# A change to a kernel

A Trainium2 kernel in raw Bass. Each change is traced through the code before it is run; then its result is given, and at the end why.

## The inputs

From the reference program:

~~~python
D_MODEL = 1024
BATCH = 1
SEQ = 1024
DEPTH = 1
DEC_BATCH = 8
DEC_SEQ = 1
PAST_LEN = 1024
PAGE_SIZE = 128
MIX_WIDTH = D_MODEL
HEAD_DIM = 64
CONV_A_WIDTH = MIX_WIDTH // 4
CONV_A_KERNEL = 31
H_DELTA = (3 * MIX_WIDTH) // (8 * HEAD_DIM)
H_FOX = (3 * MIX_WIDTH) // (8 * HEAD_DIM)
DELTA_WIDTH = H_DELTA * HEAD_DIM
FOX_WIDTH = H_FOX * HEAD_DIM
SHORT_CONV = 4
DELTA_CHUNK = 64
Q_BLOCK = 128
FORGET_BIAS_INIT = 2.0
D_FF = ((-(-8 * D_MODEL // 3) + 255) // 256) * 256
SPLITS = [
    CONV_A_WIDTH,
    2 * CONV_A_WIDTH,
    2 * CONV_A_WIDTH + 3 * DELTA_WIDTH,
    2 * CONV_A_WIDTH + 4 * DELTA_WIDTH,
    2 * CONV_A_WIDTH + 4 * DELTA_WIDTH + H_DELTA,
    2 * CONV_A_WIDTH + 4 * DELTA_WIDTH + 2 * H_DELTA,
    2 * CONV_A_WIDTH + 4 * DELTA_WIDTH + 2 * H_DELTA + 3 * FOX_WIDTH,
]
N_IN = SPLITS[-1] + H_FOX
kernel_name = 'hymba_conformer_gdn_fox_step'
~~~

The reference program's inputs, by name, type and shape:

~~~text
x_prompt: float32 [1, 1024, 1024]
x_sample: float32 [8, 1, 1024]
cache_k: float32 [1, 80, 128, 6, 64]
cache_v: float32 [1, 80, 128, 6, 64]
cache_logf: float32 [1, 80, 128, 6]
page_table: int32 [8, 8]
state_conv_a: float32 [1, 8, 30, 256]
state_conv_b: float32 [1, 8, 3, 1152]
state_delta: float32 [1, 8, 6, 64, 64]
w_in: float32 [1, 1024, 3218]
conv_a_w: float32 [1, 31, 256]
conv_a_b: float32 [1, 256]
ln_a_g: float32 [1, 256]
ln_a_b: float32 [1, 256]
conv_b_w: float32 [1, 4, 1152]
a_log: float32 [1, 6]
dt_bias: float32 [1, 6]
norm_b_g: float32 [1, 64]
f_bias: float32 [1, 6]
w_out: float32 [1, 1024, 1024]
g_pre_mix: float32 [1, 1024]
g_post_mix: float32 [1, 1024]
g_pre_ffn: float32 [1, 1024]
g_post_ffn: float32 [1, 1024]
w_gate: float32 [1, 1024, 2816]
w_up: float32 [1, 1024, 2816]
w_down: float32 [1, 2816, 1024]
~~~

## The kernel

This version passes the check below. Parts that the changes do not touch are left out, as marked.

~~~python
from contextlib import ExitStack
import concourse.bass as bass
import numpy as np
from concourse import mybir
F32 = mybir.dt.float32
F32R = mybir.dt.float32r
I32 = mybir.dt.int32
ALU = mybir.AluOpType
ACT = mybir.ActivationFunctionType
AX_X = mybir.AxisListType.X
P = 128
D = 1024
SEQ = 1024
NS = 8
T = SEQ + NS
KD = D // P
NG = 3
TG = T // NG
# ... lines 19 to 23 left out
DW = H * HD
CA = 256
KA = 31
KB = 4
DFF = 2816
NF = DFF // P
# ... lines 30 to 33 left out
COL_BETA = 2 * CA + 4 * DW
COL_QC = COL_BETA + 2 * H
COL_VC = COL_QC + 2 * DW
N_IN = COL_VC + DW + H
NV = DW + 3 * H
FIRST_TILES = COL_BETA // P
QC_TILES = 2 * DW // P
NPROJ = FIRST_TILES + QC_TILES
T_A, T_GATE, T_QB, T_KB, T_VB, T_Z, T_QC, T_KC = 0, 2, 4, 7, 10, 13, 16, 19
# ... lines 43 to 46 left out
G_PRE_MIX, G_POST_MIX, G_PRE_FFN, G_POST_FFN, CONV_A_B, LN_G, LN_B, CONV_A_W = 0, 8, 16, 24, 32, 34, 36, 38
# ... lines 48 to 52 left out
O_VTOK = O_CONST + 16640
O_PROJ = O_VTOK + 9 * NV * 4 + 24
O_H = O_PROJ + NPROJ * T * 4
O_W = O_H + 2 * KD * T * 4
O_END = 229344
COLS = KD * T * 4
# ... lines 59 to 66 left out
class Phase(ExitStack):
    def __init__(self, nc):
        super().__init__()
        self.nc, self.own = nc, []
# ... lines 71 to 75 left out
def semaphores(nc, ctx, *names):
    got = [nc.alloc_semaphore(n) for n in names]
    ctx.own.extend(got)
    return got
def constants(nc, m):
    off = O_CONST
# ... lines 82 to 92 left out
    m.ones = put("ones", [P, P])
# ... lines 94 to 99 left out
    m.cols_a = put("cols_a", [P, N_COLS_A])
# ... lines 101 to 108 left out
    at = nc.alloc_sbuf_tensor_at
# ... lines 110 to 114 left out
    off = O_FOX + 3 * NS * NPAGE * H * 4 + 288
# ... lines 116 to 140 left out
def load_and_transpose(nc, m):
    with Phase(nc) as ctx:
# ... lines 143 to 147 left out
        ps = ctx.enter_context(nc.psum_tensor("ps_xT", [P, 2, KD, P], F32))
        ps_cols = ctx.enter_context(nc.psum_tensor("ps_cols", [P, 512], F32))
        const_in, params_in, cols_done, x_turned, x_copied_even, x_spilled = semaphores(
            nc, ctx, "const_in", "params_in", "cols_done", "x_turned", "x_copied_even", "x_spilled")
        x_in = semaphores(nc, ctx, *[f"x_in{n}" for n in range(4)])
        cols_turned, x_copied_odd = semaphores(nc, ctx, "cols_turned", "x_copied_odd")
        x_copied = (x_copied_even, x_copied_odd)
        tiles = NC + 1
        with nc.Block() as block:
            @block.sync
            def _(sp):
                sp.dma_start(m.ident[:], m.tables[0]).then_inc(const_in, 16)
                for n in range(tiles):
                    if n >= 4:
                        sp.wait_ge(x_turned, n - 3)
                    if n < NC:
                        sp.dma_start(x_rows[:, n % 4], m.x_prompt[0, n * P:(n + 1) * P]).then_inc(x_in[n % 4], 16)
                    else:
                        sp.dma_start(x_rows[0:NS, n % 4], m.x_sample[:, 0]).then_inc(x_in[n % 4], 16)
                sp.wait_ge(x_copied_even, (tiles + 1) // 2)
                sp.wait_ge(x_copied_odd, tiles // 2)
                sp.dma_start(m.xT_dram, m.xT[:]).then_inc(x_spilled, 16)
                sp.wait_ge(x_spilled, 16)
            @block.scalar
            def _(act):
# ... lines 173 to 192 left out
                for n in range(1, tiles, 2):
                    act.wait_ge(x_turned, n + 1)
                    act.copy(m.xT[:, :, n * P:n * P + P], ps[:, 1]).then_inc(x_copied_odd, 1)
            @block.tensor
            def _(pe):
                pe.wait_ge(const_in, 10 * 16)
                for n in range(tiles):
                    rows = P if n < NC else NS
                    pe.wait_ge(x_in[n % 4], 16 * (n // 4 + 1))
                    if n >= 2:
                        pe.wait_ge(x_copied[n % 2], n // 2)
                    for k in range(KD):
                        last = pe.transpose(ps[:, n % 2, k, 0:rows], x_rows[0:rows, n % 4, k * P:(k + 1) * P],
                                            m.ident[0:rows, 0:rows])
                    last.then_inc(x_turned, 1)
                pe.wait_ge(params_in, 15 * 16)
                pe.transpose(ps_cols[:, 0:N_COLS_A], rows_a[:], m.ident[0:N_COLS_A, 0:N_COLS_A])
                pe.transpose(ps_cols[:, P:P + N_COLS_B], rows_b[:], m.ident[0:N_COLS_B, 0:N_COLS_B]).then_inc(
                    cols_turned, 1)
            @block.vector
            def _(dve):
                for n in range(0, tiles, 2):
                    w = P if n < NC else NS
                    dve.wait_ge(x_turned, n + 1)
                    dve.tensor_copy(m.xT[:, :, n * P:n * P + w], ps[:, 0, :, 0:w]).then_inc(x_copied_even, 1)
                for c, v in enumerate((RMS_EPS, LN_EPS, 1.0)):
                    dve.memset(m.eps[:, c:c + 1], v).then_inc(cols_done, 1)
                dve.wait_ge(cols_turned, 1)
                dve.tensor_copy(m.cols_a[:], ps_cols[:, 0:N_COLS_A]).then_inc(cols_done, 1)
                dve.tensor_copy(m.cols_b[:], ps_cols[:, P:P + N_COLS_B]).then_inc(cols_done, 1)
class Chain:
    def __init__(self, eng, sem):
        self.eng, self.sem, self.n = eng, sem, 0
# ... lines 226 to 242 left out
        last = pe.matmul(ps[:, g, t:t + TT], inv[:, c:c + 1].to_broadcast([TT, P]), m.ident[0:TT, 0:TT], start=True, stop=True)
    return last
def rms_norm(nc, m, tag, src, g, hi, lo, tmp_at):
    with Phase(nc) as ctx:
# ... lines 247 to 249 left out
        ps = ctx.enter_context(nc.psum_tensor(f"{tag}_ps", [P, NG, 512], F32))
        squared, summed, with_eps, rooted, inverted, spread, scaled, hi_done, lo_done, chain = semaphores(
            nc, ctx, *[f"{tag}_{n}" for n in ("squared", "summed", "with_eps", "rooted", "inverted", "spread",
                                              "scaled", "hi_done", "lo_done", "chain")])
        with nc.Block() as block:
            @block.scalar
            def _(act):
                for k in range(KD):
                    if k >= 2:
                        act.wait_ge(summed, k - 1)
                    act.activation(sq[:, k % 2], src[:, k], ACT.Square).then_inc(squared, 1)
                root(act, small, with_eps).then_inc(rooted, 1)
                for k in range(KD):
                    act.wait_ge(scaled, k + 1)
                    act.copy(hi[:, k], sq[:, k % 2]).then_inc(hi_done, 1)
            @block.tensor
            def _(pe):
                for k in range(KD):
                    pe.wait_ge(squared, k + 1)
                    for c in range(NT):
                        last = pe.matmul(ps_sum[:, c:c + 1], sq[:, k % 2, c * TT:(c + 1) * TT], m.ones[:, 0:1],
                                         start=(k == 0 and c == 0), stop=(k == KD - 1), skip_group_check=True)
                    last.then_inc(summed, 1)
                pe.wait_ge(inverted, 1)
                spread_tokens(pe, m, ps, small[:, 1]).then_inc(spread, 1)
            @block.vector
            def _(dve):
                step = Chain(dve, chain)
                dve.wait_ge(summed, KD)
                dve.tensor_scalar(small[:, 0], ps_sum[:, 0:NT], 1.0 / D, RMS_EPS, ALU.mult, ALU.add).then_inc(
# ... lines 280 to 282 left out
                def scale(k):
                    if k >= 2:
                        dve.wait_ge(lo_done, k - 1)
                    dve.scalar_tensor_tensor(
                        out=sq[:, k % 2].rearrange("p (g t) -> p g t", g=NG),
                        in0=src[:, k].rearrange("p (g t) -> p g t", g=NG), scalar=m.cols_a[:, g + k:g + k + 1],
                        in1=ps[:, :, 0:TG], op0=ALU.mult, op1=ALU.mult).then_inc(scaled, 1)
                scale(0)
                for k in range(KD):
                    if k + 1 < KD:
                        scale(k + 1)
                    dve.wait_ge(hi_done, k + 1)
                    dve.tensor_tensor(lo[:, k], sq[:, k % 2], hi[:, k].bitcast(F32), ALU.subtract).then_inc(lo_done, 1)
class WeightRing:
    def __init__(self, nc, ctx, tag, off):
        at = nc.alloc_sbuf_tensor_at
# ... lines 299 to 305 stand in the diff
        w_hi, w_lo_2_ahead, multiplied_2_ahead, copied_2_ahead = semaphores(
# ... lines 307 to 313 stand in the diff
                    with sp.Fori(0, tiles // 2) as i:
                        for s in range(2):
                            sp.wait_ge(w_lo_2_ahead, i * 2 + (t0 + s + 1))
                            sp.dma_start(ring.raw[s][:], w.rearrange("(k p) n -> p k n", p=P)[
# ... lines 318 to 359 stand in the diff
        raw = at("wv_raw", [P, KD, NV], F32, offset=O_PROJ)
        w_hi = at("wv_hi", [P, KD, NV], F32R, offset=O_PROJ + KD * NV * 4)
        w_lo = at("wv_lo", [P, KD, NV], F32R, offset=O_PROJ + 2 * KD * NV * 4)
        ps = ctx.enter_context(nc.psum_tensor("ps_rows", [P, 4, 512], F32))
        w_in, hi_cut, lo_cut, multiplied, copied = semaphores(
            nc, ctx, "wv_in", "wv_hi_cut", "wv_lo_cut", "rows_multiplied", "rows_copied")
        w = m.w_in[0].rearrange("(k p) n -> p k n", p=P)
        cleared, = semaphores(nc, ctx, "rows_cleared")
        with nc.Block() as block:
            @block.gpsimd
            def _(pool):
                pool.memset(m.vtok[:, NC], 0.0).then_inc(cleared, 1)
            @block.sync
            def _(sp):
                for k in range(KD):
                    sp.dma_start(raw[:, k, 0:DW + H], w[:, k, COL_VC:N_IN]).then_inc(w_in, 16)
                sp.dma_start(raw[:, :, DW + H:NV], w[:, :, COL_BETA:COL_QC]).then_inc(w_in, 16)
            @block.scalar
            def _(act):
                act.wait_ge(w_in, 16 * (KD + 1))
                for k in range(KD):
                    act.copy(w_hi[:, k], raw[:, k]).then_inc(hi_cut, 1)
            @block.vector
            def _(dve):
                for k in range(KD):
                    dve.wait_ge(hi_cut, k + 1)
                    dve.tensor_tensor(w_lo[:, k], raw[:, k], w_hi[:, k].bitcast(F32), ALU.subtract).then_inc(lo_cut, 1)
                for c in range(NC + 1):
                    rows = P if c < NC else NS
                    dve.wait_ge(multiplied, c + 1)
                    if c == NC:
                        dve.wait_ge(cleared, 1)
                    dve.tensor_copy(m.vtok[0:rows, c], ps[0:rows, c % 4, 0:NV]).then_inc(copied, 1)
            @block.tensor
            def _(pe):
                for c in range(NC + 1):
                    rows = P if c < NC else NS
                    if c >= 4:
                        pe.wait_ge(copied, c - 3)
                    for k in range(KD):
                        if c == 0:
                            pe.wait_ge(lo_cut, k + 1)
                        for n, (a, b) in enumerate(((hi, w_hi), (lo, w_hi), (hi, w_lo))):
                            last = pe.matmul(ps[0:rows, c % 4, 0:NV], a[:, k, c * P:c * P + rows], b[:, k],
                                             start=(k == 0 and n == 0), stop=(k == KD - 1 and n == 2))
                    last.then_inc(multiplied, 1)
def convolve(nc, m):
# ... lines 407 to 414 stand in the diff
        sb_rows = at("cv_sb_rows", [NS * (KB - 1), 3 * DW], F32, offset=off + 2048)
        sa = at("cv_sa", [P, 2, NS, KA - 1], F32, offset=off + 6656)
        sb = at("cv_sb", [P, 9, NS, KB - 1], F32, offset=off + 8576)
        tap_a = at("cv_tap_a", [P, NS, KA - 1], F32, offset=off + 9440)
        part = at("cv_part", [P, NS], F32, offset=off + 10400)
        part_b = at("cv_part_b", [P, 9 * NS], F32, offset=off + 10432)
        tap_b = at("cv_tap_b", [P, 9, NS, KB - 1], F32, offset=off + 21344)
        a_rows = at("cv_a_rows", [KA - 1 + NS, CA], F32, offset=off + 10720)
        b_rows = at("cv_b_rows", [KB - 1 + NS, 3 * DW], F32, offset=off + 11744)
        k_rows = at("cv_k_rows", [P, 2, DW], F32, offset=off + 16384)
# ... lines 425 to 444 stand in the diff
        w_b = lambda j, tap, n=1: m.cols_b[:, 9 * tap + j:9 * (tap + n - 1) + j + 1:9]
        y_a = m.yT[:, 0:2]
        with nc.Block() as block:
            @block.sync
            def _(sp):
                for e in range(2):
                    sp.dma_start(sa_rows[:, e], m.state_conv_a[0, e * 4:(e + 1) * 4].rearrange(
                        "b w c -> (b w) c")).then_inc(states_in, 16)
                sp.dma_start(sb_rows[:], m.state_conv_b[0].rearrange("b w c -> (b w) c")).then_inc(states_in, 16)
                sp.dma_start(m.o_conv_a_s[0, :, 0:KA - 2], m.state_conv_a[0, :, 1:KA - 1]).then_inc(stored, 16)
                sp.dma_start(m.o_conv_b_s[0, :, 0:KB - 2], m.state_conv_b[0, :, 1:KB - 1]).then_inc(stored, 16)
                sp.wait_ge(b_rows_done, 1)
                sp.dma_start(m.o_conv_b_p[0, 0], b_rows[0:KB - 1]).then_inc(stored, 16)
                sp.dma_start(m.o_conv_b_s[0, :, KB - 2], b_rows[KB - 1:KB - 1 + NS]).then_inc(stored, 16)
                sp.wait_ge(a_rows_done, 1)
                sp.dma_start(m.o_conv_a_p[0, 0], a_rows[0:KA - 1]).then_inc(stored, 16)
                sp.dma_start(m.o_conv_a_s[0, :, KA - 2], a_rows[KA - 1:KA - 1 + NS]).then_inc(stored, 16)
# ... lines 462 to 475 left out
                sp.wait_ge(stored, 16 * 8)
            @block.tensor
            def _(pe):
                for j in range(9):
                    last = pe.transpose(ps_rows[0:11, j // 3, j % 3 * P:j % 3 * P + P],
                                        m.proj[:, T_QB + j, SEQ - KB + 1:T], m.ident[:])
                last.then_inc(b_turned, 1)
                pe.wait_ge(states_in, 48)
                for e in range(2):
                    for j in range(2):
                        pe.transpose(ps_state[:, 0, (2 * j + e) * 120:(2 * j + e + 1) * 120],
                                     sa_rows[:, e, j * P:(j + 1) * P], m.ident[0:120, 0:120])
                for j in range(9):
# ... lines 489 to 495 stand in the diff
                for c in range(NC + 1):
                    rows = P if c < NC else NS
                    if c >= 2:
                        pe.wait_ge(k_copied, c - 1)
                    for j in range(PAIRS):
                        last = pe.transpose(ps_k[0:rows, c % 2, j * P:(j + 1) * P],
                                            m.proj[:, T_KC + j, c * P:c * P + rows], m.ident[:])
# ... lines 503 to 512 left out
                for c in range(NT):
                    g, t = divmod(c * TT, TG)
                    last = pe.transpose(ps_rows[0:2 * H, g, t:t + TT], small[:, 1, c * 2 * H:(c + 1) * 2 * H],
                                        m.ident[0:TT, 0:TT])
                last.then_inc(b_inv_turned, 1)
                pe.wait_ge(b_inv_copied, 1)
                for j in range(6):
                    if j >= 1:
                        pe.wait_ge(b_normed, j)
                    for g in range(NG):
# ... lines 523 to 533 stand in the diff
                    pe.wait_ge(a_squared, j + 1)
                    for c in range(NT):
                        last = pe.matmul(ps_k[0:TT, 1, c:c + 1], acc[:, j, c * TT:(c + 1) * TT], m.ones[:, 0:1],
                                         start=(j == 0 and c == 0), stop=(j == 1), skip_group_check=True)
                last.then_inc(a_summed, 1)
                pe.wait_ge(a_inverted, 1)
                spread_tokens(pe, m, ps_rows, small_a[:, 1]).then_inc(a_spread, 1)
# ... lines 541 to 547 stand in the diff
                last.then_inc(b_rows_done, 1)
# ... lines 549 to 556 stand in the diff
                    rows = P if c < NC else NS
                    act.wait_ge(k_turned, c + 1)
                    if c >= 2:
                        act.wait_ge(k_stored[c % 2], 16 * (c // 2))
                    act.copy(k_rows[0:rows, c % 2], ps_k[0:rows, c % 2, 0:DW]).then_inc(k_copied, 1)
                for j in range(3):
                    act.activation(m.proj[:, T_Z + j], m.proj[:, T_Z + j], ACT.Silu).then_inc(z_silu, 1)
                with act.Fori(0, 3) as i:
                    for s in range(3):
                        act.wait_ge(b_conv, i * 15 + 5 * (s + 1))
                        act.activation(m.proj[:, bass.ds(i * 3 + (T_QB + s), 1), :].rearrange("p a t -> p (a t)"),
                                       acc[:, s], ACT.Silu).then_inc(b_silu_3_ahead, 1)
                for j in range(6):
# ... lines 570 to 573 left out
                    act.activation(acc[:, j % 3], m.proj[:, T_QB + j], ACT.Square).then_inc(b_squared, 1)
# ... lines 575 to 577 left out
                act.copy(grouped(acc[0:2 * H, 0]), ps_rows[0:2 * H, :, 0:TG]).then_inc(b_inv_copied, 1)
                for j in range(2):
                    act.wait_ge(a_centred, j + 1)
                    act.activation(acc[:, j], y_a[:, j], ACT.Square).then_inc(a_squared, 1)
                root(act, small_a, a_eps).then_inc(a_rooted, 1)
                for j in range(2):
                    act.wait_ge(a_scaled, j + 1)
                    act.activation(y_a[:, j], y_a[:, j], ACT.Silu, scale=m.cols_a[:, LN_G + j:LN_G + j + 1],
# ... lines 586 to 592 stand in the diff
                                               max_val=NPHYS - 1)
                        pool.dma_start(m.fs_logf[:, b, g], m.cache_logf[0, bass.ds(page, 1)].rearrange(
                            "a t h -> (a t) h")).then_inc(m.logf_in, 16)
# ... lines 596 to 603 stand in the diff
                        [P, NS, KA - 1]), ALU.mult))
# ... lines 605 to 612 stand in the diff
                step(last)
                step(dve.tensor_reduce(part_b[:], tap_b[:].rearrange("p j b w -> p (j b) w"), AX_X, ALU.add))
                dve.wait_ge(b_turned, 1)
                with dve.Fori(0, 3) as i:
                    for s in range(3):
                        tile = m.proj[:, bass.ds(i * 3 + (T_QB + s), 1), :].rearrange("p a t -> p (a t)")
                        w = lambda tap: m.cols_b[:, bass.ds(i * 3 + (9 * tap + s), 1)]
                        dve.wait_ge(b_silu_3_ahead, i * 3 + (s + 1))
                        dve.tensor_scalar(acc[:, s, 0:T], tile, w(3), None, ALU.mult).then_inc(b_conv, 1)
                        for n, tap in enumerate((2, 1, 0)):
                            dve.wait_ge(b_conv, i * 15 + (s * 5 + n + 1))
                            dve.scalar_tensor_tensor(out=acc[:, s, n + 1:SEQ], in0=tile[:, 0:SEQ - n - 1],
                                                     scalar=w(tap), in1=acc[:, s, n + 1:SEQ],
# ... lines 626 to 643 stand in the diff
                for j in range(6):
                    dve.wait_ge(b_spread, j + 1)
                    tile = grouped(m.proj[:, T_QB + j])
                    dve.scalar_tensor_tensor(out=tile, in0=tile, scalar=SCALE if j < 3 else 1.0,
                                             in1=ps_rows[:, :, 0:TG], op0=ALU.mult, op1=ALU.mult).then_inc(b_normed, 1)
# ... lines 649 to 655 stand in the diff
                inverse_root(dve, step, small_a, a_rooted).then_inc(a_inverted, 1)
                dve.wait_ge(a_spread, 1)
                for j in range(2):
                    dve.tensor_tensor(grouped(y_a[:, j]), grouped(y_a[:, j]), ps_rows[:, :, 0:TG],
                                      ALU.mult).then_inc(a_scaled, 1)
def gates(nc, m):
    with Phase(nc) as ctx:
        off = O_H + KD * T * 4
        at = nc.alloc_sbuf_tensor_at
# ... lines 665 to 671 left out
        args, exps, ones, logs, chain, stored, done = semaphores(
            nc, ctx, "gt_args", "gt_exps", "gt_ones", "gt_logs", "gt_chain", "gt_stored", "gt_done")
        spread = lambda v: v.unsqueeze(1).broadcast_to([P, n, H])
        raw = m.vtok[:, :, DW:NV]
# ... lines 676 to 680 left out
        turned, rows_done, own_done, own_spread, later_summed, biased = semaphores(
            nc, ctx, *["gt_" + t for t in ("turned", "rows_done", "own_done", "own_spread", "later_summed", "biased")])
        flat = lambda t: t.rearrange("p b g h -> p (b g h)")
        with nc.Block() as block:
            @block.sync
            def _(sp):
                sp.wait_ge(done, 1)
                sp.dma_start(m.o_f_p[0, 0].rearrange("(c p) h -> p c h", p=P), m.gates[:, 0:NC, 0:H]).then_inc(
                    stored, 16)
                sp.dma_start(m.o_f_s[0, :, 0], m.gates[0:NS, NC, 0:H]).then_inc(stored, 16)
                sp.wait_ge(stored, 32)
            @block.tensor
            def _(pe):
# ... lines 694 to 701 left out
                pe.matmul(ps_bias[:, 0:NS * NPAGE * H], m.ones[:], flat(later[:]), start=False, stop=True).then_inc(
# ... lines 703 to 710 left out
            def _(act):
                act.activation(rate[:], m.rows6[:, H:2 * H], ACT.Exp).then_inc(exps, 1)
                act.activation(b[:], raw[:, :, H:2 * H], ACT.Exp, scale=-1.0).then_inc(exps, 1)
                act.wait_ge(args, 1)
                act.activation(e[:], w[:], ACT.Exp, scale=-1.0).then_inc(exps, 1)
                act.wait_ge(ones, 1)
# ... lines 717 to 719 left out
                act.copy(k_rows[:], ps_k[0:NS, 0:DW]).then_inc(rows_done, 1)
                act.copy(m.fs_v_cols[:].rearrange("p m b -> p (m b)"), ps_v[:, 0:PAIRS * NS]).then_inc(rows_done, 1)
# ... lines 722 to 726 left out
            def _(dve):
# ... lines 728 to 736 left out
                dve.sem_inc(ones, 1)
# ... lines 738 to 753 left out
                dve.tensor_tensor(own[:], own[:], m.gates[0:NS, NC, 0:H], ALU.subtract).then_inc(own_done, 1)
                dve.memset(later[:, :, NPAGE - 1], 0.0).then_inc(later_summed, 1)
                dve.wait_ge(m.logf_in, 16 * NS * NPAGE)
                for g in reversed(range(NPAGE - 1)):
                    dve.wait_ge(later_summed, NPAGE - 1 - g)
                    dve.tensor_tensor(later[:, :, g], later[:, :, g + 1], m.fs_logf[:, :, g + 1], ALU.add).then_inc(
                        later_summed, 1)
def delta_rule(nc, m):
    with Phase(nc) as ctx:
        off = O_H + KD * T * 4
# ... lines 764 to 790 left out
        ps = ctx.enter_context(nc.psum_tensor("dl_ps", [P, 8, 512], F32))
# ... lines 792 to 802 left out
        (staged, gate_staged, cum_ready, exp_ready, beta_ready, prod_ready, diff_done, decay_done, q_exp_done,
         beta_used, lower_done, qk_done, lower_turned, t_init, tt_init, kv_turned_1, rhs_done, x_done, y_done,
         tt_done, t_done, w_done, neg_w_done, v_done, v_copied, q_decayed_1, o_done, o_copied_2, s_done,
         s_updated_1, chain, s_zero, final_stored, cums_copied, sequence_set, q_spread, q_used, scored) = semaphores(nc, ctx, *["dl_" + n for n in names])
        with nc.Block() as block:
            @block.sync
            def _(sp):
                load_pages(sp, m, m.cache_k, 0, m.fs_keys, m.keys_in)
                load_pages(sp, m, m.cache_v, 0, m.fs_values[0], m.values_in[0])
                for b in range(1, NS + 1):
                    sp.wait_ge(scored, b)
                    if b < NS:
                        load_pages(sp, m, m.cache_k, b, m.fs_keys, m.keys_in)
                load_pages(sp, m, m.cache_v, 1, m.fs_values[1], m.values_in[1])
                sp.wait_ge(s_updated_1, NC + 1)
                for e in range(2):
                    sp.dma_start(m.o_delta_p[0, 0].rearrange("(m e) k v -> e k m v", e=2)[e],
                                 m.state[half(e)]).then_inc(final_stored, 16)
                sp.wait_ge(final_stored, 32)
# ... lines 822 to 1029 left out
        off = O_H + KD * T * 4
        at = nc.alloc_sbuf_tensor_at
# ... lines 1032 to 1057 left out
        ps = ctx.enter_context(nc.psum_tensor("ds_ps", [P, 8, 512], F32))
# ... lines 1059 to 1079 left out
            def _(sp):
                for e in range(2):
                    for i in range(PAIRS):
                        sp.dma_start(state[half(e), :, i], m.state_delta[0, :, 2 * i + e].rearrange(
                            "b k v -> k b v")).then_inc(states_in, 16)
                sp.wait_ge(x_chain, 5)
                for e in range(2):
                    for i in range(PAIRS):
                        sp.dma_start(m.o_delta_s[0, :, 2 * i + e].rearrange("b k v -> k b v"),
                                     state[half(e), :, i]).then_inc(stored, 16)
                sp.wait_ge(stored, 96)
# ... lines 1091 to 1244 left out
        off = O_H + KD * T * 4
# ... lines 1246 to 1253 left out
        before = put("before", [P, NC, H])
# ... lines 1255 to 1297 left out
            def _(sp):
                for b in range(EARLY, NS):
                    load_pages(sp, m, m.cache_v, b, m.fs_values[b], m.values_in[EARLY])
            @block.gpsimd
            def _(pool):
                pool.wait_ge(neg_c_done, 1)
                with pool.Fori(0, PAIRS) as j:
                    pool.wait_ge(pair_done_1, j + 1)
                    pool.tensor_copy(neg_c2[:], neg_c[:, bass.ds(j * 2, 2)]).then_inc(bias_staged, 1)
# ... lines 1307 to 1463 left out
            def _(act):
                for k in range(KD):
                    act.copy(hi[:, k], src[:, k]).then_inc(hi_cut, 1)
            @block.vector
            def _(dve):
                for k in range(KD):
                    dve.wait_ge(hi_cut, k + 1)
                    dve.tensor_tensor(lo[:, k], src[:, k], hi[:, k].bitcast(F32), ALU.subtract).then_inc(lo_cut, 1)
def add_normed(nc, m, tag, src, g, base, tmp_at, spill=None, rows_out=None):
    with Phase(nc) as ctx:
# ... lines 1474 to 1477 left out
        ps = ctx.enter_context(nc.psum_tensor(f"{tag}_ps", [P, NG, 512], F32))
        ps_rows = ctx.enter_context(nc.psum_tensor(f"{tag}_ps_rows", [P, 2, 2, 512], F32))
# ... lines 1480 to 1485 left out
        grouped = lambda t: t.rearrange("p (g t) -> p g t", g=NG)
# ... lines 1487 to 1504 left out
            def _(act):
                for k in range(KD):
                    if k >= 2:
                        act.wait_ge(summed, k - 1)
                    act.activation(sq[:, k % 2], src[:, k], ACT.Square).then_inc(squared, 1)
                root(act, small, with_eps).then_inc(rooted, 1)
                if spill is None:
                    for c in range(1, NC + 1, 2):
                        act.wait_ge(rows_turned, c + 1)
                        if c >= 2:
                            act.wait_ge(rows_stored[1], 16 * (c // 2))
                        act.copy(rows[:, 1].rearrange("p (a n) -> p a n", a=2), ps_rows[:, 1]).then_inc(copied_act, 1)
# ... lines 1517 to 1561 left out
def feed_forward(nc, m, hi, lo, acc):
    with Phase(nc) as ctx:
        off = O_FFN
        at = nc.alloc_sbuf_tensor_at
# ... lines 1566 to 1573 left out
        raw = [put(f"raw{s}", [P, KD, P]) for s in range(2)]
        w_hi = [put(f"w_hi{s}", [P, KD, P], F32R) for s in range(2)]
# ... lines 1576 to 1579 left out
        h_hi = [put(f"h_hi{s}", [P, T], F32R) for s in range(2)]
        h_lo = [put(f"h_lo{s}", [P, T], F32R) for s in range(2)]
# ... lines 1582 to 1585 left out
        (w_hi_cut, w_lo_cut, d_hi_cut, d_lo_cut, multiplied, gated, hidden, hid_hi, hid_lo, down_done, down_added,
         cleared) = semaphores(
             nc, ctx, *["ff_" + n for n in ("w_hi_cut", "w_lo_cut", "d_hi_cut", "d_lo_cut", "multiplied", "gated",
                                            "hidden", "hid_hi", "hid_lo", "down_done", "down_added", "cleared")])
        w_in = semaphores(nc, ctx, "ff_w_in0", "ff_w_in1")
        d_in = semaphores(nc, ctx, "ff_d_in0", "ff_d_in1")
        pairs = NF // 2
# ... lines 1593 to 1601 left out
        with nc.Block() as block:
            @block.sync
            def _(sp):
                def load(i, t, first_use):
                    if not first_use:
                        sp.wait_ge(w_lo_cut, i * 4 + (t - 1))
                    sp.dma_start(raw[t % 2][:], weights[t % 2][:, :, bass.ds(i * (2 * P) + t // 2 * P, P)]).then_inc(
                        w_in[t % 2], 16)
                def body(i, first, last):
                    load(i, 2, False)
                    load(i, 3, False)
                    for f in range(2):
                        if not first:
                            sp.wait_ge(d_lo_cut, i * 2)
                        sp.dma_start(d_raw[f][:], m.w_down[0, bass.ds(i * (2 * P) + f * P, P)]).then_inc(d_in[f], 16)
# ... lines 1617 to 1623 left out
            def _(act):
                def cut(i, t, first_use=False):
                    act.wait_ge(w_in[t % 2], i * 32 + (t // 2 + 1) * 16)
                    if not first_use:
                        act.wait_ge(multiplied, i * 4 + (t - 1))
                    act.copy(w_hi[t % 2][:], raw[t % 2][:]).then_inc(w_hi_cut, 1)
                def silu(i, f, first=False):
# ... lines 1631 to 1633 left out
                    act.activation(hid[:].rearrange("p (g t) -> p g t", g=NG), ps_w[0][:, :, 0:TG], ACT.Silu).then_inc(
                        gated, 1)
                def cut_hidden(i, f):
                    act.wait_ge(hidden, i * 2 + (f + 1))
                    act.copy(h_hi[f][:], hid[:]).then_inc(hid_hi, 1)
                def body(i, first, last):
# ... lines 1640 to 1642 left out
                    for f in range(2):
# ... lines 1644 to 1646 left out
                        act.copy(d_hi[f][:], d_raw[f][:]).then_inc(d_hi_cut, 1)
# ... lines 1648 to 1656 left out
            def _(dve):
                def cut(i, t):
                    dve.wait_ge(w_hi_cut, i * 4 + (t + 1))
                    dve.tensor_tensor(w_lo[t % 2][:], raw[t % 2][:], w_hi[t % 2][:].bitcast(F32),
                                      ALU.subtract).then_inc(w_lo_cut, 1)
                def hidden_tile(i, f):
                    dve.wait_ge(gated, i * 2 + (f + 1))
                    dve.wait_ge(multiplied, i * 4 + (2 * f + 2))
                    group = hid[:].rearrange("p (g t) -> p g t", g=NG)
                    dve.tensor_tensor(group, group, ps_w[1][:, :, 0:TG], ALU.mult).then_inc(hidden, 1)
                    dve.wait_ge(hid_hi, i * 2 + (f + 1))
                    dve.tensor_tensor(h_lo[f][:], hid[:], h_hi[f][:].bitcast(F32), ALU.subtract).then_inc(hid_lo, 1)
                def add_down(i):
                    for u, (n, g) in enumerate(units):
                        dve.wait_ge(down_done, i * U + (u + 1))
                        part = acc[:, n, g * TG:(g + 1) * TG]
                        dve.tensor_tensor(part, part, ps_d[u % 2][:, 0:TG], ALU.add).then_inc(down_added, 1)
                def body(i, first, last):
# ... lines 1675 to 1678 left out
                    for f in range(2):
                        dve.wait_ge(d_hi_cut, i * 2 + (f + 1))
                        dve.tensor_tensor(d_lo[f][:], d_raw[f][:], d_hi[f][:].bitcast(F32), ALU.subtract).then_inc(
# ... lines 1682 to 1693 left out
            def _(pe):
                def gate_up(i, t, first_use=False):
                    pe.wait_ge(w_lo_cut, i * 4 + (t + 1))
                    if not first_use:
                        pe.wait_ge((gated, hidden)[t % 2], i * 2 + t // 2)
# ... lines 1699 to 1729 left out
                down(pairs - 1, False)
def program(nc, m):
    at = nc.alloc_sbuf_tensor_at
# ... lines 1733 to 1735 left out
    m.vtok = at("vtok", [P, NC + 1, NV], F32, offset=O_VTOK)
    fox_sample_tensors(nc, m)
    load_and_transpose(nc, m)
    h_hi = at("h_hi", [P, KD, T], F32R, offset=O_H)
    h_lo = at("h_lo", [P, KD, T], F32R, offset=O_H + COLS)
# ... lines 1741 to 1747 stand in the diff
    delta_rule(nc, m)
    samples(nc, m)
    fox_prompt(nc, m)
    y_hi = at("y_hi", [P, KD, T], F32R, offset=O_PROJ)
    y_lo = at("y_lo", [P, KD, T], F32R, offset=O_PROJ + COLS)
    split(nc, m, m.yT, y_hi, y_lo)
    mix = at("mix", [P, KD, T], F32, offset=O_H)
    project(nc, m, "out", m.w_out[0], ((0, KD),), y_hi, y_lo, mix)
    x1 = at("x1", [P, KD, T], F32, offset=O_H + COLS)
    add_normed(nc, m, "mid", mix, G_POST_MIX, x1, O_PROJ, spill=m.x1_dram)
# ... lines 1758 to 1764 left out
def tables():
    i = np.arange(P)
    row, col = i[:, None], i[None, :]
# ... lines 1768 to 1822 left out
~~~

## The check

Each version is built for the chip and then run in the instruction-level simulator with its race detector on. The run must end, and the outputs must be finite and agree with the reference within bounds. A version can fail by a data race, a semaphore race, a deadlock, NaN or inf, wrong values, a read of memory that it has not written, or a refusal by the build. The simulator fills memory that was never written with NaN and refuses most reads of bytes that still belong to an earlier tile. The race detector takes semaphore waits and drains, with what follows from them, as order. Queue order serves between TensorE's matmuls and transposes, except in the row-tile case below; on another engine it does not order a compute instruction's write after an earlier compute instruction's read, whatever the distance. It also counts as data races, when nothing orders them, two engines on one PSUM bank and 32-partition quadrant, reads included; two matmuls from different row tiles of one tiling mode into one bank and quadrant; and two Pool instructions in which different Q7 cores both read or both write the same 16 partitions, the cores being counted from each operand's start partition. A wait on an engine's compute instruction covers its earlier compute instructions. Most reads of SBUF or PSUM bytes last written under another tensor's name are refused, padding included.

## Change 1, to the kernel above

~~~diff
--- before.py
+++ after.py
@@ -299,7 +299,48 @@
         self.raw = [at(f"{tag}_raw{s}", [P, KD, P], F32, offset=off + s * 4096) for s in range(2)]
         self.hi = [at(f"{tag}_whi{s}", [P, KD, P], F32R, offset=off + 8192 + s * 4096) for s in range(2)]
         self.lo = [at(f"{tag}_wlo{s}", [P, KD, P], F32R, offset=off + 16384 + s * 4096) for s in range(2)]
-def project(nc, m, tag, w, spans, hi, lo, out):
+class Taps:
+    PAIRS_OF_INPUTS = 2
+    FIRST_LOOP = 3
+    PER_TILE = 3
+    def __init__(self, nc, m, ctx):
+        self.m = m
+        self.a_val, self.gate = m.proj[:, T_A:T_A + 2], m.proj[:, T_GATE:T_GATE + 2]
+        self.pad = nc.alloc_sbuf_tensor_at("tp_pad", [P, 2, KA - 1 + SEQ], F32, offset=O_PROJ + T_QC * T * 4)
+        self.gated, self.u_done, self.zeroed, self.padded, self.a_conv = semaphores(
+            nc, ctx, "tp_gated", "tp_u_done", "tp_zeroed", "tp_padded", "tp_a_conv")
+        self.end_loop = self.FIRST_LOOP + (KA - 1) // (2 * self.PER_TILE)
+        assert (KA - 1) % (2 * self.PER_TILE) == 0 and 2 * self.end_loop <= T_QC
+    def w(self, j, tap):
+        c = CONV_A_W + 2 * tap + j
+        return self.m.cols_a[:, c:c + 1]
+    def scalar(self, act):
+        act.activation(self.gate, self.gate, ACT.Sigmoid).then_inc(self.gated, 1)
+        act.wait_ge(self.u_done, 1)
+        act.copy(self.pad[:, :, KA - 1:], self.a_val[:, :, 0:SEQ]).then_inc(self.padded, 1)
+    def gpsimd(self, pool):
+        pool.memset(self.pad[:, :, 0:KA - 1], 0.0).then_inc(self.zeroed, 1)
+    def multiply(self, dve):
+        dve.wait_ge(self.gated, 1)
+        dve.tensor_tensor(self.a_val, self.a_val, self.gate, ALU.mult).then_inc(self.u_done, 1)
+    def first(self, dve):
+        dve.wait_ge(self.zeroed, 1)
+        dve.wait_ge(self.padded, 1)
+        for j in range(2):
+            dve.tensor_scalar(self.gate[:, j, 0:SEQ], self.pad[:, j, 0:SEQ], self.w(j, 0),
+                              self.m.cols_a[:, CONV_A_B + j:CONV_A_B + j + 1], ALU.mult, ALU.add).then_inc(
+                                  self.a_conv, 1)
+    def some(self, dve, i, s):
+        for n in range(self.PER_TILE):
+            tap = lambda scale, more: i * (2 * self.PER_TILE * scale) + (
+                (s * self.PER_TILE + n + 1 - 2 * self.PER_TILE * self.FIRST_LOOP) * scale + more)
+            for j in range(2):
+                dve.wait_ge(self.a_conv, tap(2, j - 1))
+                dve.scalar_tensor_tensor(
+                    out=self.gate[:, j, 0:SEQ], in0=self.pad[:, j, bass.ds(tap(1, 0), SEQ)],
+                    scalar=self.m.cols_a[:, bass.ds(tap(2, CONV_A_W + j), 1)], in1=self.gate[:, j, 0:SEQ],
+                    op0=ALU.mult, op1=ALU.add).then_inc(self.a_conv, 1)
+def project(nc, m, tag, w, spans, hi, lo, out, with_taps=False):
     with Phase(nc) as ctx:
         ring = WeightRing(nc, ctx, tag, O_W)
         ps = [ctx.enter_context(nc.psum_tensor(f"{tag}_ps{s}", [P, NG, 512], F32)) for s in range(2)]
@@ -307,7 +348,13 @@
             nc, ctx, *[f"{tag}_{n}" for n in ("w_hi", "w_lo_2_ahead", "multiplied_2_ahead", "copied_2_ahead")])
         w_in = semaphores(nc, ctx, f"{tag}_w_in0", f"{tag}_w_in1")
         firsts = [sum(n for _, n in spans[:i]) for i in range(len(spans))]
+        pairs = sum(n for _, n in spans) // 2
+        taps = Taps(nc, m, ctx) if with_taps else None
         with nc.Block() as block:
+            @block.gpsimd
+            def _(pool):
+                if taps:
+                    taps.gpsimd(pool)
             @block.sync
             def _(sp):
                 for (col, tiles), t0 in zip(spans, firsts):
@@ -318,42 +365,67 @@
                                 :, :, bass.ds(i * (2 * P) + (col + s * P), P)]).then_inc(w_in[s], 16)
             @block.scalar
             def _(act):
-                for (col, tiles), t0 in zip(spans, firsts):
-                    with act.Fori(0, tiles // 2) as i:
+                def cut(i, s):
+                    act.wait_ge(w_in[s], i * 16 + 16)
+                    act.wait_ge(multiplied_2_ahead, i * 2 + (s + 1))
+                    act.copy(ring.hi[s][:], ring.raw[s][:]).then_inc(w_hi, 1)
+                first = 0
+                if taps:
+                    first = Taps.FIRST_LOOP
+                    for i in range(first):
                         for s in range(2):
-                            act.wait_ge(w_in[s], i * 16 + (t0 // 2 + 1) * 16)
-                            act.wait_ge(multiplied_2_ahead, i * 2 + (t0 + s + 1))
-                            act.copy(ring.hi[s][:], ring.raw[s][:]).then_inc(w_hi, 1)
+                            cut(i, s)
+                    act.wait_ge(copied_2_ahead, 2 + 2 * Taps.PAIRS_OF_INPUTS)
+                    taps.scalar(act)
+                with act.Fori(first, pairs) as i:
+                    for s in range(2):
+                        cut(i, s)
             @block.vector
             def _(dve):
                 dve.sem_inc(w_lo_2_ahead, 2)
                 dve.sem_inc(copied_2_ahead, 2)
-                for (col, tiles), t0 in zip(spans, firsts):
-                    with dve.Fori(0, tiles // 2) as i:
-                        for s in range(2):
-                            dve.wait_ge(w_hi, i * 2 + (t0 + s + 1))
-                            dve.tensor_tensor(ring.lo[s][:], ring.raw[s][:], ring.hi[s][:].bitcast(F32),
-                                              ALU.subtract).then_inc(w_lo_2_ahead, 1)
-                        for s in range(2):
-                            dve.wait_ge(multiplied_2_ahead, i * 2 + (t0 + s + 3))
-                            dve.tensor_copy(out[:, bass.ds(i * 2 + (t0 + s), 1), :].rearrange(
-                                "p a (g t) -> p (a g) t", g=NG), ps[s][:, :, 0:TG]).then_inc(copied_2_ahead, 1)
+                def cut(i, s):
+                    dve.wait_ge(w_hi, i * 2 + (s + 1))
+                    dve.tensor_tensor(ring.lo[s % 2][:], ring.raw[s % 2][:], ring.hi[s % 2][:].bitcast(F32),
+                                      ALU.subtract).then_inc(w_lo_2_ahead, 1)
+                def copy(i, s):
+                    dve.wait_ge(multiplied_2_ahead, i * 2 + (s + 3))
+                    dve.tensor_copy(out[:, bass.ds(i * 2 + s, 1), :].rearrange("p a (g t) -> p (a g) t", g=NG),
+                                    ps[s][:, :, 0:TG]).then_inc(copied_2_ahead, 1)
+                def pair(i, between):
+                    for s in range(2):
+                        cut(i, s + 1)
+                        between(i, s)
+                        copy(i, s)
+                nothing = lambda i, s: None
+                cut(0, 0)
+                if taps:
+                    with dve.Fori(0, Taps.PAIRS_OF_INPUTS) as i:
+                        pair(i, nothing)
+                    pair(Taps.PAIRS_OF_INPUTS, lambda i, s: taps.first(dve) if s else taps.multiply(dve))
+                    with dve.Fori(Taps.FIRST_LOOP, taps.end_loop) as i:
+                        pair(i, lambda i, s: taps.some(dve, i, s))
+                    dve.wait_ge(taps.a_conv, 2 * KA)
+                with dve.Fori(taps.end_loop if taps else 0, pairs - 1) as i:
+                    pair(i, nothing)
+                cut(pairs - 1, 1)
+                copy(pairs - 1, 0)
+                copy(pairs - 1, 1)
             @block.tensor
             def _(pe):
                 pe.sem_inc(multiplied_2_ahead, 2)
-                for (col, tiles), t0 in zip(spans, firsts):
-                    with pe.Fori(0, tiles // 2) as i:
-                        for s in range(2):
-                            pe.wait_ge(w_lo_2_ahead, i * 2 + (t0 + s + 3))
-                            pe.wait_ge(copied_2_ahead, i * 2 + (t0 + s + 1))
-                            for k in range(KD):
-                                for n, (a, b) in enumerate(((ring.hi, hi), (ring.hi, lo), (ring.lo, hi))):
-                                    for g in range(NG):
-                                        last = pe.matmul(ps[s][:, g, 0:TG], a[s][:, k],
-                                                         b[:, k, g * TG:(g + 1) * TG],
-                                                         start=(k == 0 and n == 0),
-                                                         stop=(k == KD - 1 and n == 2))
-                            last.then_inc(multiplied_2_ahead, 1)
+                with pe.Fori(0, pairs) as i:
+                    for s in range(2):
+                        pe.wait_ge(w_lo_2_ahead, i * 2 + (s + 3))
+                        pe.wait_ge(copied_2_ahead, i * 2 + (s + 1))
+                        for k in range(KD):
+                            for n, (a, b) in enumerate(((ring.hi, hi), (ring.hi, lo), (ring.lo, hi))):
+                                for g in range(NG):
+                                    last = pe.matmul(ps[s][:, g, 0:TG], a[s][:, k],
+                                                     b[:, k, g * TG:(g + 1) * TG],
+                                                     start=(k == 0 and n == 0),
+                                                     stop=(k == KD - 1 and n == 2))
+                        last.then_inc(multiplied_2_ahead, 1)
 def project_rows(nc, m, hi, lo):
     with Phase(nc) as ctx:
         at = nc.alloc_sbuf_tensor_at
@@ -407,8 +479,6 @@
     with Phase(nc) as ctx:
         at = nc.alloc_sbuf_tensor_at
         off = O_H + KD * T * 4
-        pad = at("cv_pad", [P, 2, KA - 1 + SEQ], F32, offset=off)
-        off += (2 * (KA - 1 + SEQ) * 4 + 31) // 32 * 32
         acc = at("cv_acc", [P, 3, T], F32, offset=off)
         off += 3 * T * 4
         sa_rows = at("cv_sa_rows", [4 * (KA - 1), 2, CA], F32, offset=off)
@@ -425,20 +495,20 @@
         small = at("cv_small", [TT, 3, NT * 2 * H], F32, offset=off + 19456)
         small_a = at("cv_small_a", [TT, 3, NT], F32, offset=off + 21184)
         assert off + 22208 <= O_END
-        a_val, gate = m.proj[:, T_A:T_A + 2], m.proj[:, T_GATE:T_GATE + 2]
+        a_val, a_sum = m.proj[:, T_A:T_A + 2], m.proj[:, T_GATE:T_GATE + 2]
         ps_state = ctx.enter_context(nc.psum_tensor("cv_ps_state", [P, 2, 512], F32))
         ps_rows = ctx.enter_context(nc.psum_tensor("cv_ps_rows", [P, 3, 512], F32))
         ps_k = ctx.enter_context(nc.psum_tensor("cv_ps_k", [P, 2, 512], F32))
         ps_a = ctx.enter_context(nc.psum_tensor("cv_ps_a", [P, 512], F32))
-        names = ("states_in", "states_turned", "states_copied", "gated", "u_done", "padded", "a_conv", "a_turned",
+        names = ("states_in", "states_turned", "states_copied", "a_turned",
                  "a_rows_done", "b_turned", "b_rows_done", "k_turned", "k_copied", "b_conv", "b_silu_3_ahead", "b_squared",
                  "b_summed", "b_eps", "b_rooted", "b_inverted", "b_inv_turned", "b_inv_copied", "b_spread", "b_normed", "chain", "z_silu",
-                 "a_mean", "a_centred", "a_squared", "a_summed", "a_eps", "a_rooted", "a_inverted", "a_spread",
-                 "a_scaled", "zeroed", "stored")
-        (states_in, states_turned, states_copied, gated, u_done, padded, a_conv, a_turned, a_rows_done, b_turned,
+                 "a_samples", "a_mean", "a_centred", "a_squared", "a_summed", "a_eps", "a_rooted", "a_inverted", "a_spread",
+                 "a_scaled", "stored")
+        (states_in, states_turned, states_copied, a_turned, a_rows_done, b_turned,
          b_rows_done, k_turned, k_copied, b_conv, b_silu_3_ahead, b_squared, b_summed, b_eps, b_rooted, b_inverted, b_inv_turned, b_inv_copied, b_spread,
-         b_normed, chain, z_silu, a_mean, a_centred, a_squared, a_summed, a_eps, a_rooted, a_inverted,
-         a_spread, a_scaled, zeroed, stored) = semaphores(nc, ctx, *["cv_" + n for n in names])
+         b_normed, chain, z_silu, a_samples, a_mean, a_centred, a_squared, a_summed, a_eps, a_rooted, a_inverted,
+         a_spread, a_scaled, stored) = semaphores(nc, ctx, *["cv_" + n for n in names])
         k_stored = semaphores(nc, ctx, "cv_k_stored0", "cv_k_stored1")
         grouped = lambda x: x.rearrange("p (g t) -> p g t", g=NG)
         w_a = lambda j, tap, n=1: m.cols_a[:, CONV_A_W + 2 * tap + j:CONV_A_W + 2 * (tap + n - 1) + j + 1:2]
@@ -489,7 +559,6 @@
                     last = pe.transpose(ps_state[:, 1, j * 24:(j + 1) * 24], sb_rows[:, j * P:(j + 1) * P],
                                         m.ident[0:24, 0:24])
                 last.then_inc(states_turned, 1)
-                pe.wait_ge(u_done, 1)
                 for j in range(2):
                     last = pe.transpose(ps_a[0:KA - 1 + NS, j * P:(j + 1) * P], a_val[:, j, SEQ - KA + 1:T], m.ident[:])
                 last.then_inc(a_turned, 1)
@@ -523,11 +592,11 @@
                         last = pe.matmul(ps_rows[:, g, 0:TG], m.head_rows[:, j], acc[0:2 * H, 0, g * TG:(g + 1) * TG],
                                          start=True, stop=True)
                     last.then_inc(b_spread, 1)
-                pe.wait_ge(a_conv, 2 * KA)
+                pe.wait_ge(a_samples, 2)
                 pe.wait_ge(b_normed, 6)
                 for j in range(2):
                     for g in range(NG):
-                        last = pe.matmul(ps_rows[:, g, 0:TG], m.ones[:], y_a[:, j, g * TG:(g + 1) * TG],
+                        last = pe.matmul(ps_rows[:, g, 0:TG], m.ones[:], a_sum[:, j, g * TG:(g + 1) * TG],
                                          start=(j == 0), stop=(j == 1))
                 last.then_inc(a_mean, 1)
                 for j in range(2):
@@ -541,7 +610,6 @@
             @block.scalar
             def _(act):
                 act.sem_inc(b_silu_3_ahead, 3)
-                act.activation(gate, gate, ACT.Sigmoid).then_inc(gated, 1)
                 act.wait_ge(b_turned, 1)
                 for g in range(NG):
                     last = act.copy(b_rows[:, g * DW:(g + 1) * DW], ps_rows[0:11, g, 0:DW])
@@ -549,8 +617,6 @@
                 act.wait_ge(states_turned, 1)
                 act.copy(sa[:].rearrange("p j b w -> p (j b w)"), ps_state[:, 0, 0:480])
                 act.copy(sb[:].rearrange("p j b w -> p (j b w)"), ps_state[:, 1, 0:216]).then_inc(states_copied, 1)
-                act.wait_ge(u_done, 1)
-                act.copy(pad[:, :, KA - 1:], a_val[:, :, 0:SEQ]).then_inc(padded, 1)
                 act.wait_ge(a_turned, 1)
                 act.copy(a_rows[:], ps_a[0:KA - 1 + NS, 0:CA]).then_inc(a_rows_done, 1)
                 for c in range(NC + 1):
@@ -586,7 +652,6 @@
                                    bias=m.cols_a[:, LN_B + j:LN_B + j + 1])
             @block.gpsimd
             def _(pool):
-                pool.memset(pad[:, :, 0:KA - 1], 0.0).then_inc(zeroed, 1)
                 for b in range(NS):
                     for g in range(NPAGE):
                         page = pool.value_load(m.pages[0:1, b * NPAGE + g:b * NPAGE + g + 1], min_val=0,
@@ -596,8 +661,6 @@
             @block.vector
             def _(dve):
                 step = Chain(dve, chain)
-                dve.wait_ge(gated, 1)
-                dve.tensor_tensor(a_val, a_val, gate, ALU.mult).then_inc(u_done, 1)
                 dve.wait_ge(states_copied, 1)
                 for j in range(2):
                     step(dve.tensor_tensor(tap_a[:], sa[:, j], w_a(j, 0, KA - 1).unsqueeze(1).broadcast_to(
@@ -605,8 +668,8 @@
                     step(dve.tensor_reduce(part[:], tap_a[:], AX_X, ALU.add))
                     step(dve.scalar_tensor_tensor(out=part[:], in0=a_val[:, j, SEQ:T], scalar=w_a(j, KA - 1),
                                                   in1=part[:], op0=ALU.mult, op1=ALU.add))
-                    step(dve.tensor_scalar(y_a[:, j, SEQ:T], part[:], m.cols_a[:, CONV_A_B + j:CONV_A_B + j + 1],
-                                           None, ALU.add))
+                    dve.tensor_scalar(a_sum[:, j, SEQ:T], part[:], m.cols_a[:, CONV_A_B + j:CONV_A_B + j + 1],
+                                      None, ALU.add).then_inc(a_samples, 1)
                 for j in range(9):
                     last = dve.tensor_tensor(tap_b[:, j], sb[:, j], w_b(j, 0, KB - 1).unsqueeze(1).broadcast_to(
                         [P, NS, KB - 1]), ALU.mult)
@@ -626,18 +689,6 @@
                                                      op0=ALU.mult, op1=ALU.add).then_inc(b_conv, 1)
                         dve.tensor_tensor(acc[:, s, SEQ:T], acc[:, s, SEQ:T], part_b[:, bass.ds(i * 24 + s * 8, NS)],
                                           ALU.add).then_inc(b_conv, 1)
-                dve.wait_ge(zeroed, 1)
-                dve.wait_ge(padded, 1)
-                for j in range(2):
-                    dve.tensor_scalar(y_a[:, j, 0:SEQ], pad[:, j, 0:SEQ], w_a(j, 0),
-                                      m.cols_a[:, CONV_A_B + j:CONV_A_B + j + 1], ALU.mult, ALU.add).then_inc(a_conv, 1)
-                with dve.Fori(1, KA) as tap:
-                    for j in range(2):
-                        dve.wait_ge(a_conv, tap * 2 + (j - 1))
-                        dve.scalar_tensor_tensor(
-                            out=y_a[:, j, 0:SEQ], in0=pad[:, j, bass.ds(tap, SEQ)],
-                            scalar=m.cols_a[:, bass.ds(tap * 2 + (CONV_A_W + j), 1)], in1=y_a[:, j, 0:SEQ],
-                            op0=ALU.mult, op1=ALU.add).then_inc(a_conv, 1)
                 dve.wait_ge(b_summed, 6)
                 dve.tensor_scalar(small[:, 0], ps_k[0:TT, 0, 0:NT * 2 * H], 1e-6, None, ALU.add).then_inc(b_eps, 1)
                 inverse_root(dve, step, small, b_rooted).then_inc(b_inverted, 1)
@@ -649,7 +700,7 @@
                 dve.wait_ge(a_mean, 1)
                 for j in range(2):
                     dve.scalar_tensor_tensor(out=grouped(y_a[:, j]), in0=ps_rows[:, :, 0:TG], scalar=-1.0 / CA,
-                                             in1=grouped(y_a[:, j]), op0=ALU.mult, op1=ALU.add).then_inc(a_centred, 1)
+                                             in1=grouped(a_sum[:, j]), op0=ALU.mult, op1=ALU.add).then_inc(a_centred, 1)
                 dve.wait_ge(a_summed, 1)
                 dve.tensor_scalar(small_a[:, 0], ps_k[0:TT, 1, 0:NT], 1.0 / CA, LN_EPS, ALU.mult, ALU.add).then_inc(
                     a_eps, 1)
@@ -1741,7 +1792,8 @@
     rms_norm(nc, m, "pre", m.xT, G_PRE_MIX, h_hi, h_lo, O_W)
     project_rows(nc, m, h_hi, h_lo)
     m.proj = at("proj", [P, NPROJ, T], F32, offset=O_PROJ)
-    project(nc, m, "in", m.w_in[0], ((0, FIRST_TILES), (COL_QC, QC_TILES)), h_hi, h_lo, m.proj)
+    project(nc, m, "in", m.w_in[0], ((0, FIRST_TILES), (COL_QC, QC_TILES)), h_hi, h_lo, m.proj,
+            with_taps=True)
     m.yT = at("yT", [P, KD, T], F32, offset=O_H)
     convolve(nc, m)
     gates(nc, m)
~~~

### Trace

Step 1. Hunks in order.
- `Taps`: new tensor `tp_pad` [P,2,1054] F32 at `O_PROJ + T_QC*T*4`; five semaphores; methods on ACT, Pool and DVE over proj tiles 0..3.
- `project`: `pairs`, `taps`, a gpsimd body. ACT and PE loops now run over global pairs, and ACT breaks after three pairs. DVE cuts one tile ahead and runs taps between.
- `convolve`: `cv_pad` goes and `off` drops; `gate` becomes `a_sum`; `a_samples` is added, while `gated`, `u_done`, `padded`, `a_conv` and `zeroed` go.
- PE: the `u_done` wait goes; `a_conv` becomes `a_samples`, and the mean reads `a_sum`.
- ACT, Pool, DVE: sigmoid, pad copy, memset, product and tap loop go; sample columns and centring are retargeted.
- `program`: `with_taps=True`.

Step 2. Numbers. H=6, DW=384, COL_BETA=2048, FIRST_TILES=16, NPROJ=22, T=1032 and TG=344. `pairs`=11 for "in" and 4 for "out". `end_loop` = 3 + 30//6 = 8. The assert needs 30%6==0 and 16<=16, and both hold.

Step 3. Does any tile copy hit the pad while it is live? The pad starts at 16*4128 = 66048 bytes past `O_PROJ` and is 8432 bytes long, so it lies under tiles 16, 17 and 176 bytes of 18. Tile 16 is copied by pair 8. Pairs 0..7 end at tile 15, whose last byte is 66047. Before pair 8 stands `dve.wait_ge(taps.a_conv, 2 * KA)`, 62. Increments: `first` gives 2, five loop trips give 12 each, total 62. So every pad read has completed, and the DVE write after DVE reads rests on a wait. `wv_raw`, `wv_hi` and `wv_lo` took 3*12864 = 38592 bytes, below the pad. Later proj copies write whole 1032-column tiles, so no pad bytes remain under readable tiles.

Step 4. Ring order on DVE: cut tile 0, then per pair cut(2i+1), copy(2i), cut(2i+2), copy(2i+1). Writing `lo[0]` for tile 2i+2 needs tile 2i multiplied; copy(i,0) waited `multiplied_2_ahead` >= 2i+3, which is 2 plus 2i+1 tiles. Writing `lo[1]` for tile 2i+1 needs tile 2i-1; copy(i-1,1) waited 2i+2. In the first pair nothing has used `lo[1]` before its cut. PSUM: PE waits `copied_2_ahead` >= t+1, so tile t-2 has left `ps[s]`, and DVE reads after tile t is done. No bank is shared at one time.

Step 5. Can the look-ahead cut deadlock? cut(i,2) waits `w_hi` >= 2i+3. ACT cuts tile 2i+2 when `multiplied_2_ahead` >= 2i+3, that is, tile 2i multiplied. PE needs for tile 2i only `w_lo` >= 2i+3 (already cut) and copied tile 2i-2. For i=0: cut 0, cut 1, copy 0, cut 2, copy 1. Middle, i=5: cut 11 needs ACT's tile 11, which needs tile 9 multiplied, met at copy(4,1). Last: pair 9 cuts tile 20; the tail cuts 21 and copies 20, 21. Loads wait `w_lo_2_ahead` >= t+1, that is, tile t-2 cut, also across the two spans. "out" runs three pairs and the tail on tiles 6 and 7.

Step 6. ACT's interlude. It cuts tiles 0..5 first; tile 5 needs `multiplied_2_ahead` >= 6, tiles 0..3. Then `act.wait_ge(copied_2_ahead, 6)`, met by copy(1,1). DVE reaches that copy after cutting tile 4, which ACT has already produced. Then sigmoid gives `gated`. DVE in pair 2 cuts tile 5, waits `gated`, multiplies and increments `u_done`. It copies tile 4, then waits `w_hi` >= 7. ACT waits `u_done`, fills the pad and enters cut(3,0), needing tile 4 multiplied; PE can do that. DVE then cuts 6, runs `first` and copies 5. The cycle never closes.

Step 7. Data order of those accesses. Tiles 0..3, written by DVE, are read by ACT behind value 6. The product reads tiles 0 and 1, which DVE wrote itself: `gated` comes after ACT's wait on those copies. `first` overwrites gate columns that the product read, on the same engine. `padded` is incremented after ACT waited `u_done`, so that read is finished. Pad columns 0..29 come from Pool behind `zeroed`, 30..1053 from ACT behind `padded`, all under `tp_pad`.

Step 8. Tap indices. `tap(1,0)` = 6i + 3s+n+1-18. i=3,s=0,n=0: 1. i=5,s=1,n=0: 30+4-18 = 16. i=7,s=1,n=2: 42+6-18 = 30. The wait is 2*tap+j-1: at tap 1 it is 1 and 2, at tap 30 it is 59 and 60. The last write to channel group j is increment 2(tap-1)+j+1, the same number. The weight column is 38+2*tap+j, as in `w`. The pad slice ends at 30+1024 = 1054, in bounds. All 30 looped taps occur once and bias enters in `first`. Only the additive constants are negative; each resulting value is at least 1.

Step 9. Operand legality: Pool touches SBUF only, and each DVE tensor input starts at partition 0, so the Trainium skill's warning on VectorE (two SBUF inputs in different quadrants) does not apply. The "out" call gives Pool an empty body, which waits for nothing.

Step 10. Convolve. Sample columns: `part` is read by the j=0 `tensor_scalar`, which no longer has a step, and j=1's `tensor_reduce` overwrites `part`. Is that an unordered write after read? Between them stands `step(dve.tensor_tensor(tap_a[:]...))`. `Chain`'s body is left out, but `step` receives an already issued instruction, and the dependent steps need it to be waited for afterwards. A wait on that later instruction covers the earlier `tensor_scalar`. After j=1, `part` is not written in the printed lines.

Step 11. Is `a_sum` complete at the mean? Columns 0..1023 were made in the earlier block, columns 1024..1031 here, and PE waits `a_samples` 2. PE's `b_normed` 6 still guards `ps_rows`. Centring waits `a_mean`, so DVE's own sample writes are covered, and it writes all 1032 columns of `y_a` before ACT squares them. Thus no `yT` column of tiles 0 and 1 is read unwritten.

Step 12. Removed waits. PE's transposes of `a_val` and the part step use the gated product from the previous block. Dropping `padded` and `zeroed` frees no other buffer: the convolve scratch offsets stay mutually disjoint (`k_rows` ends at 19456 and `small` at 21184). The whole layout moves down 8448 bytes into the old pad's place, and the `O_END` assert gains room. Lines 462 to 475, 570 to 573 and 575 to 577 are not shown; nothing rests on them.

Step 13. Weighing. No fault was met. The riskiest access is the copy of tile 16 over the live pad, closed by `dve.wait_ge(taps.a_conv, 2 * KA)`; next is the `part` reuse, closed by the j=1 `tap_a` step. Remaining doubt is the hidden `Chain` body and the builder's treatment of the long register expressions. The forecast is that the version passes.

Verdict before the run: it passes the check (chance of passing: 89 in 100).

### Result

The version passed the check.

## Why change 1 passed

A near version failed with a data race:

~~~text
RaceCondition: Single-core race (core 0)
WRITE(proj_841) without proper synchronization with prior op READ(tp_pad_848) which is DVE instruction #143, but this WRITE is only synchronized with DVE instructions through #142.
[cut]
~~~

From that version to this one:

~~~diff
--- before.py
+++ after.py
@@ -406,4 +406,5 @@
                     with dve.Fori(Taps.FIRST_LOOP, taps.end_loop) as i:
                         pair(i, lambda i, s: taps.some(dve, i, s))
+                    dve.wait_ge(taps.a_conv, 2 * KA)
                 with dve.Fori(taps.end_loop if taps else 0, pairs - 1) as i:
                     pair(i, nothing)
~~~

The risky place is the copy of tile 16. `tp_pad` starts at `O_PROJ + T_QC * T * 4`, byte 66048 of proj, and that copy overwrites its first 4128 bytes. The last taps read the pad on DVE, and `pair(8)` writes it on DVE. By the checker's stated rule, queue order there does not order a write after an earlier read.

The waits inside `some` stop short. At tap 30 they ask `a_conv` for 59 and 60, so the taps that give 61 and 62 are covered by none of them. Nor do the copy's own waits help. `multiplied_2_ahead` at 19 means tile 16 is multiplied, which rests on its cut and on tile 14's copy, both issued before the last six tap instructions. `dve.wait_ge(taps.a_conv, 2 * KA)` asks for 62, the full count, before `pair(8)`.

Without that line the near version failed: WRITE(proj_841) against READ(tp_pad_848), DVE instruction #143, synchronized only through #142. Likely #143 is tap 30 for j=0 and #142 is tap 29 for j=1, the instruction that brings the count to 60; the message names neither. The rule is the checker's, shown by the message. What the chip would do without the wait was not run.

The trace in hindsight. The forecast was right. Step 3 decided it: it placed the pad under tiles 16, 17 and 176 bytes of 18, summed `a_conv` to 2 + 5*12 = 62, and closed the overwrite with the wait before pair 8. Step 8's final waits of 59 and 60 show why that line is not redundant, though the trace did not draw this out. Step 10, on the reuse of `part`, rested on a guess about the left-out `Chain` body; the pass settles that doubt for the simulator only, and the doubt about the builder's treatment of the long register expressions for the build as well.

To carry over. When scratch data is placed under output tiles that a later loop trip writes, find the first trip that overlaps it and check that a wait covers the last reader's full count, even on the same DVE queue, since per-step waits can stop short of the final reads.
